# A change to a kernel

A Trainium2 kernel in raw Bass. Each change is traced through the code before it is run; then its result is given, and at the end why.

## The inputs

From the reference program:

~~~python
D_MODEL = 1024
BATCH = 1
SEQ = 512
DEPTH = 1
D_MIX = D_MODEL
D_A = D_MIX // 2
D_B = D_MIX - D_A
N_HEADS_A = 8
HEAD_DIM_A = D_A // N_HEADS_A
N_GROUPS_B = 8
GROUP_DIM_B = D_B // N_GROUPS_B
CHUNK = 128
CONV_WIDTH = 31
D_IN = 2 * D_A + 2 * D_B
D_FF = -(-8 * D_MODEL // (3 * 256)) * 256
N_MOD = 6
EPS = 1e-6
DEPTH_2 = 2
HEAD_DIM = 64
FOX_HEADS = 8
NSA_HEADS = 8
NSA_KV_GROUPS = 2
NSA_GROUP_SIZE = NSA_HEADS // NSA_KV_GROUPS
CMP_BLOCK = 32
CMP_STRIDE = 16
SLC_BLOCK = 64
N_SELECT = 16
WINDOW = 512
Q_BLOCK = 128
POOL_WINDOWS = (2, 4, 8, 16)
POOL_GROUP = D_MODEL // len(POOL_WINDOWS)
FFN_HIDDEN = -(-8 * D_MODEL // (3 * 256)) * 256
RMS_EPS = 1e-6
NEG_INF = -1e30
BIG = 1e30
N_EVEN = (DEPTH_2 + 1) // 2
N_ODD = DEPTH_2 // 2
MIX_WIDTH = (FOX_HEADS + NSA_HEADS) * HEAD_DIM
KV_DIM = NSA_KV_GROUPS * HEAD_DIM
IN_COLS = sum(IN_SIZES)
_drawn_inputs = setup_inputs
def setup_inputs(seed=0):
    out = dict(first_inputs(seed))
    for name, value in second_inputs(seed + 1).items():
        if name != "x":
            out[name + "_2"] = value
    return out
def setup_inputs(seed=0):
    import zlib
    import numpy as np
    out = dict(_drawn_inputs(seed))
    spreads = {}
    factors = {'b_in': 4.644, 'a_ln_g': 4.483, 'a_ln_b': 8.0, 'b_conv_b': 4.27, 'b_gn_b': 6.684}
    for name, (base, spread) in spreads.items():
        noise = np.random.default_rng([zlib.crc32(name.encode()), seed]).standard_normal(out[name].shape)
        drawn = base * np.exp(spread * noise) if base else spread * noise
        out[name] = __import__('jax').numpy.asarray(drawn.astype(out[name].dtype))
    for name, factor in factors.items():
        out[name] = (out[name] * factor).astype(out[name].dtype)
    return out
~~~

## The kernel

This version passes the check below. Parts that the changes do not touch are left out, as marked.

~~~python
from contextlib import ExitStack
import numpy as np
import concourse.bass as bass
from concourse import mybir
F32 = mybir.dt.float32
F32R = mybir.dt.float32r
ALU = mybir.AluOpType
ACT = mybir.ActivationFunctionType
P = 128
S = 512
D = 1024
C = D // P
TC = S // P
DA = D // 2
# ... lines 15 to 20 left out
KH = CF // 2
# ... lines 22 to 31 left out
COL = {}
_at = 0
for _n, _w in _SIZES:
    COL[_n] = _at
    _at += _w
NVEC = _at
ADA_N = 8
ADA_A = 2 * C
ADA_B = (ADA_N - 4) * C
ADA_C = 2 * C
PER = ADA_B // 16
R_P1 = ADA_A // 4
# ... lines 44 to 49 stand in the diff
    _r += G[_n]
    _b += 0 if _n == "pool" else 4 * G[_n]
    _o += 8 if _n == "pool" else (2 if _n.startswith("ffo") else 4) * G[_n]
def build_program(nc, xT, vec, ada_w, w_in, w_out, ffi, ffo, ln_rows, ws, bs, att_w, att_out, bf, pe, w1, w2,
                  pool_w, f2i, f2o, outT):
    ctx = ExitStack()
    with ctx:
        def sb(name, shape, dt=F32):
            return ctx.enter_context(nc.sbuf_tensor(name, shape, dt))
        def sem(name):
            return ctx.enter_context(nc.semaphore(name))
        RAW = [sb(f"raw{i}", [P, KH * P]) for i in range(4)]
        WH = [sb(f"w_hi{i}", [P, KH * P], F32R) for i in range(2)]
# ... lines 63 to 68 stand in the diff
        VEC = sb("vec_sb", [P, NVEC])
        MOD = sb("mod", [P, 64])
        GS = sb("gs", [P, 3, C])
        PG = sb("pool_gs", [P, C])
        CACT = sb("c_act", [P, C])
        IDN = sb("ident", [P, P])
        ONE = sb("ones", [P, P])
        STAT = sb("stat", [P, 16])
        NHALF = sb("nhalf", [P, 4])
        ACC = TMP2[:, 0, :]
        DG = TMP2[:, 1, :]
        LX, LA, LE, NG = TMP[0:NH, 0, :], TMP[0:NH, 1, :], TMP2[0:NH, 0, :], TMP2[0:3 * NH, 1, :]
        PS = [ctx.enter_context(nc.psum_tensor(f"bank{i}", [P, S], F32)) for i in range(2)]
        QB = ctx.enter_context(nc.psum_tensor("bank23", [P, 2, S], F32))
# ... lines 83 to 89 stand in the diff
                return life.enter_context(nc.sbuf_tensor(name, shape, dt))
            U = lb("u_act", [P, CA, S])
            V = lb("v_act", [P, CA, S])
            Y = lb("y_pad", [P, CA, S + TAPS - 1])
# ... lines 94 to 106 left out
            AAC = lb("ada_acc", [P, ADA_N - 2, D])
            AWB = lb("ada_w", [P, 4, D])
            R8 = SIG[0:GB, :]
        with ExitStack() as life:
            def lb2(name, shape, dt=F32):
                return life.enter_context(nc.sbuf_tensor(name, shape, dt))
            with ExitStack() as sub:
                W1B = sub.enter_context(nc.sbuf_tensor("w1b", [P, 2, CMPB, P], F32))
            AH = lb2("ao_hi", [P, C, S], F32R)
            AL = lb2("ao_lo", [P, C, S], F32R)
# ... lines 117 to 149 left out
            AST = lb2("att_stat", [P, 3, 40])
        with ExitStack() as life:
            def lb3(name, shape, dt=F32):
                return life.enter_context(nc.sbuf_tensor(name, shape, dt))
# ... lines 154 to 159 stand in the diff
            PCS = life.enter_context(nc.sbuf_tensor("pool_cs", [P, 2, S + 16], F32))
            PINV = life.enter_context(nc.sbuf_tensor("pool_inv", [P, 4, 16], F32))
            PIN = life.enter_context(nc.sbuf_tensor("pool_in", [P, C, S], F32))
            PTM = life.enter_context(nc.sbuf_tensor("pool_tmp", [P, 2, S], F32))
        ld = [sem(f"raw_loaded{i}") for i in range(4)]
        whi, wlo, mm = sem("w_hi_ready"), sem("w_lo_ready"), sem("block_multiplied")
        ev = [sem(f"bank{i}_evacuated") for i in range(2)]
        raw_used = sem("raw_block_used")
        ld_ada = [sem(f"ada_block_loaded{i}") for i in range(4)]
        ada_used = sem("ada_block_added")
        ld_late = [sem(f"late_ada_loaded{i}") for i in range(2)]
        late_mul, late_used = sem("late_ada_multiplied"), sem("late_ada_added")
        ada_mul = sem("ada_block_multiplied")
        ada_sum = sem("ada_vector_summed")
        ld_x, ld_vec, ld_ln, ld_ws, ld_bs, ld_att = (sem(n) for n in (
            "x_loaded", "vec_loaded", "ln_loaded", "ws_loaded", "bs_loaded", "att_const_loaded"))
        const_ready, pool_chain, c_ready, mod_ready = (sem(n) for n in (
            "const_ready", "pool_chain", "c_ready", "mod_ready"))
        store_done = sem("store_done")
        ld_small = sem("att_vectors_loaded")
        wait_held = sem("wait_held")
        x_ready = sem("x_final")
        n_ms = sem("norm_mean_square")
        n_rs = sem("norm_power")
        n_dg = sem("norm_diagonal")
        n_rb = sem("norm_broadcast")
        n_sq = sem("norm_squares")
        n_used = sem("norm_squares_summed")
        n_acc = sem("norm_running_sum")
# ... lines 189 to 194 stand in the diff
                self.sq, self.used, self.acc, self.t, self.hi, self.lo = at
# ... lines 196 to 203 stand in the diff
            nj[k] = Norm(q + 1, at, counts[2])
            at = [a + b for a, b in zip(at, counts)]
        def split_hi(n, par, s, kc, rnd, first=False):
            nc.scalar.wait_ge(ld[s], 16 * (rnd + 1))
            if not first:
                nc.scalar.wait_ge(mm, n - 1)
            nc.scalar.activation(WH[par][:, 0:kc * P], RAW[s][:, 0:kc * P], ACT.Copy).then_inc(whi, 1)
        def split_lo(n, par, s, kc):
            nc.vector.wait_ge(whi, n + 1)
            nc.vector.tensor_tensor(WL[par][:, 0:kc * P], RAW[s][:, 0:kc * P],
                                    WH[par][:, 0:kc * P].bitcast(F32), ALU.subtract).then_inc(wlo, 1)
# ... lines 215 to 227 left out
        def phase_splits(name, eng, step, evac):
            kc, nxt = kc_of(name), follow(name)
            uniform = nxt is not None and nxt[0] == kc
            def body(g, last):
                for t in range(4):
                    n = N0[name] + 4 * g + t
                    if t < 2:
                        step(n + 2, t % 2, t + 2, kc, ROUND[name] + g)
                    elif not last:
                        step(n + 2, t % 2, t - 2, kc, ROUND[name] + g + 1)
                    elif nxt is not None:
                        step(n + 2, t % 2, t - 2, nxt[0], nxt[1])
                    evac(g, t)
            groups(eng, G[name], uniform, body)
        def act_step(n, par, s, kc, rnd):
            split_hi(n, par, s, kc, rnd)
        def dve_step(n, par, s, kc, rnd):
            split_lo(n, par, s, kc)
        def block(n, par, kc, hi, lo, k0, bank, start, stop, ready=None, between=None):
            pe_ = nc.tensor
            pe_.wait_ge(wlo, n + 1)
            for k in range(kc):
                if ready is not None:
                    pe_.wait_ge(n_lo, ready + k + 1)
                w_h, w_l = WH[par][:, k * P:(k + 1) * P], WL[par][:, k * P:(k + 1) * P]
                pe_.matmul(bank[:, :], w_h, hi[:, k0 + k, :], start=start and k == 0, stop=False)
                pe_.matmul(bank[:, :], w_h, lo[:, k0 + k, :], start=False, stop=False)
                last = pe_.matmul(bank[:, :], w_l, hi[:, k0 + k, :], start=False, stop=stop and k == kc - 1)
                if between is not None and k < kc - 1:
                    between(k)
            last.then_inc(mm, 1)
        def pe_phase(name, hi, lo, ready):
            with nc.tensor.Fori(0, G[name]) as g:
                for t in range(4):
# ... lines 262 to 267 stand in the diff
                    if t % 2 == 0:
                        nc.tensor.wait_ge(ev[t // 2], O0[name] // 2 + g)
                    nc.tensor.wait_ge(hid_ready, KH * (t % 2 + 1))
                    block(N0[name] + 4 * g + t, t % 2, KH, FH, FL, KH * (t % 2), PS[t // 2],
                          t % 2 == 0, t % 2 == 1)
        def pe_sum(nj_):
            nc.tensor.wait_ge(n_acc, nj_.acc_end)
            for i in range(TC):
                m = nc.tensor.matmul(NS[:, i:i + 1], ACC[:, i * P:(i + 1) * P], ONE[:, 0:1], start=True, stop=True)
            m.then_inc(n_used, 1)
# ... lines 278 to 297 stand in the diff
            return M[:, k, :]
        def act_squares(nj_, K, src, ready, dst):
            for k in range(K):
                ready(k)
                nc.scalar.activation(dst(k), src(k), ACT.Square).then_inc(n_sq, 1)
        def pool_sum(nj_, K, sq):
            nc.gpsimd.wait_ge(n_sq, nj_.sq + 1)
            for k in range(1, K):
                nc.gpsimd.wait_ge(n_sq, nj_.sq + k + 1)
                if k > 1:
                    nc.gpsimd.wait_ge(n_acc, nj_.acc + k - 1)
                nc.gpsimd.tensor_tensor(ACC, sq(k), sq(0) if k == 1 else ACC, ALU.add).then_inc(n_acc, 1)
        def act_parts(nj_, K, k0=0, shift=None):
            for k in range(K):
                nc.scalar.wait_ge(n_t, nj_.t + k + 1)
                if shift is None:
                    nc.scalar.activation(HH[:, k0 + k, :], TMP[:, k % 2, :], ACT.Copy).then_inc(n_hi, 1)
                else:
                    nc.scalar.activation(HH[:, k0 + k, :], TMP[:, k % 2, :], ACT.Identity,
                                         bias=shift(k)).then_inc(n_hi, 1)
        def dve_parts(nj_, K, src, gain, k0=0, shift=None):
            nc.vector.wait_ge(n_rb, nj_.count)
            def low(k):
                nc.vector.wait_ge(n_hi, nj_.hi + k + 1)
                hi = HH[:, k0 + k, :].bitcast(F32)
                if shift is None:
                    nc.vector.tensor_tensor(HL[:, k0 + k, :], TMP[:, k % 2, :], hi, ALU.subtract).then_inc(n_lo, 1)
                else:
                    nc.vector.scalar_tensor_tensor(HL[:, k0 + k, :], TMP[:, k % 2, :], shift(k), hi, ALU.add,
                                                   ALU.subtract).then_inc(n_lo, 1)
            for k in range(K):
                if k >= 2:
                    nc.vector.wait_ge(n_lo, nj_.lo + k - 1)
                nc.vector.scalar_tensor_tensor(TMP[:, k % 2, :], src(k), gain(k), RB[:, :], ALU.mult,
                                               ALU.mult).then_inc(n_t, 1)
                if k >= 1:
                    low(k - 1)
            low(K - 1)
        def vcol(name, k):
            return VEC[:, COL[name] + k:COL[name] + k + 1]
        def dve_clear_acc(nj_):
            nc.vector.memset(ACC, 0.0).then_inc(n_acc, 1)
        def dve_gated(nj_, name, m, b, gate0):
            cnt = O0[name] // 2
            nc.vector.wait_ge(mm, m[1])
            nc.vector.scalar_tensor_tensor(X[:, bass.ds(m[0], 1), :], PS[b][:, :].rearrange("p (a s) -> p a s", a=1),
                                           MOD[:, bass.ds(gate0 + m[0], 1)], X[:, bass.ds(m[0], 1), :],
                                           ALU.mult, ALU.add).then_inc(ev[b], 1)
            nc.vector.wait_ge(n_sq, nj_.sq + m[0] + 1)
            nc.vector.wait_ge(n_acc, nj_.acc + m[0] + 1)
            nc.vector.tensor_tensor(ACC, ACC, TMP[:, b, :], ALU.add).then_inc(n_acc, 1)
# ... lines 349 to 367 stand in the diff
                nc.vector.wait_ge(n_t, nj_.t + k + 1)
                nc.vector.tensor_tensor(X[:, k, :], X[:, k, :], TMP[:, k % 2, :], ALU.add).then_inc(xs, 1)
            for k in range(C):
                if k >= 2:
                    nc.vector.wait_ge(xs, k - 1)
                nc.vector.tensor_tensor(TMP[:, k % 2, :], M[:, k, :], RB[:, :], ALU.mult).then_inc(n_t, 1)
# ... lines 374 to 380 stand in the diff
            if t % 2 == 0:
                nc.scalar.wait_ge(mm, N0[name] + 4 * g + t + 1)
                nc.scalar.activation(TMP[:, t // 2, :], PS[0][:, :], ACT.Silu).then_inc(ev[0], 1)
            else:
# ... lines 385 to 390 stand in the diff
                nc.vector.wait_ge(mm, N0[name] + 4 * g + t + 1)
                nc.vector.wait_ge(ev[0], o + 1)
                nc.vector.wait_ge(wlo, N0[name] + 4 * g + t + 2)
                nc.vector.tensor_tensor(TMP2[:, t // 2, :], TMP[:, t // 2, :], PS[1][:, :],
                                        ALU.mult).then_inc(ev[1], 1)
                nc.vector.wait_ge(s["hid_hi"], j + 1)
                nc.vector.tensor_tensor(FL[:, bass.ds(j, 1), :], TMP2[:, t // 2:t // 2 + 1, :],
                                        FH[:, bass.ds(j, 1), :].bitcast(F32), ALU.subtract).then_inc(s["hid_lo"], 1)
        j1 = {k: sem("p1_" + k) for k in (
            "y", "vt", "vtc", "bn", "bna", "msv", "rsv", "ln1", "ln", "conv", "gm", "xc", "sq", "var", "v32", "sd", "rc",
            "r8t", "r8", "gb", "gx", "yb", "sp", "ya1", "ya")}
        a5 = {k: sem("a5_" + k) for k in (
            "xf", "abs", "ex", "lnx", "lf", "cs", "cr", "ctc", "ngt", "ngc", "hc", "g0", "g1t", "g1", "kc2", "kcf",
            "vcf", "vct", "vctc", "vt", "vtc")}
        a6 = {k: sem("a6_" + k) for k in (
# ... lines 406 to 416 left out
        def _(sp):
# ... lines 418 to 479 left out
        def _(pool):
# ... lines 481 to 506 left out
            with pool.Fori(0, ADA_N - 4) as j:
                acc = AAC[:, bass.ds(2 + j, 1), :].rearrange("p a n -> p (a n)")
# ... lines 509 to 529 left out
            for i in range(ADA_C):
                w, acc = LW[:, i % 2, :], LACC[:, i // C, :]
# ... lines 532 to 573 left out
            pool.memset(STAT[:, 15:16], 0.0).then_inc(const_ready, 1)
            for r, q in (("r1", "q1"), ("r2", "q2")):
                pool_rsqrt(nj[r])
                if q == "q2":
                    for w in range(4):
                        chain(pool.iota(PINV[:, w, :], pattern=[[1, 16]], base=1, channel_multiplier=0,
                                        allow_small_or_imprecise_dtypes=True))
# ... lines 581 to 588 stand in the diff
                        pool.wait_ge(p10["cs"], k + 1)
                        if k >= 2:
                            pool.wait_ge(p10["in"], k - 1)
# ... lines 592 to 599 stand in the diff
            def ada_sums(j, bank, sem_, count):
                pe_.wait_ge(sem_, count)
                for k in range(C):
                    acc = (AAC[:, j, :] if j < ADA_N - 2 else LACC[:, j - ADA_N + 2, :])[:, k * P:(k + 1) * P]
                    m = pe_.matmul(bank[:, C * j + k:C * j + k + 1], acc, ONE[:, 0:1],
# ... lines 605 to 607 left out
            pe_sum(nj["n1"])
# ... lines 609 to 710 left out
            def lin_step(name, j, k, first=None, last=None):
                t, n = j % 2, N0[name] + j
                hi, lo = (AH, AL) if name == "att_out" else (HH, HL)
# ... lines 714 to 718 left out
                w_h, w_l = WH[t][:, k * P:(k + 1) * P], WL[t][:, k * P:(k + 1) * P]
# ... lines 720 to 845 left out
            for j in range(C):
                if j < 2:
                    lin_step("att_out", j, 3, False, False)
                    lin_step("att_out", j, 7, False, True)
                else:
                    for k in range(C):
# ... lines 852 to 865 stand in the diff
                for mo in range(2):
                    o = 2 * gr + mo
                    pe_.wait_ge(ev[mo], O0["pool"] // 2 + gr)
                    for k in range(2):
                        m = pe_.matmul(PS[mo][:, :], RAW[gr][:, (2 * mo + k) * P:(2 * mo + k + 1) * P],
                                       PIN[:, 2 * gr + k, :], start=(k == 0), stop=(k == 1))
                    if mo == 0:
                        m.then_inc(p10["d"], 1)
# ... lines 874 to 882 stand in the diff
        @blk.scalar
        def _(act):
            act.wait_ge(ld_vec, 16)
            act.activation(CACT[:, :], VEC[:, COL["c"]:COL["c"] + C], ACT.Silu).then_inc(c_ready, 1)
            act.wait_ge(ld_x, 16)
            act_squares(nj["n1"], C, lambda k: X[:, k, :], lambda k: None, sq_p1)
            split_hi(0, 0, 0, C, R_P1, first=True)
            split_hi(1, 1, 1, C, R_P1, first=True)
            act_parts(nj["n1"], C, shift=lambda k: MOD[:, k:k + 1])
            def ada_products(i0, n):
                for i in range(i0, i0 + n):
                    act.wait_ge(ld_ada[i % 4], 16 * (i // 4 + 1))
                    act.activation(AWB[:, i % 4, :], AWB[:, i % 4, :], ACT.Copy,
                                   scale=CACT[:, i % C:i % C + 1]).then_inc(ada_mul, 1)
# ... lines 897 to 932 left out
            for c in range(CA):
                act.wait_ge(j1["gx"], c + 1)
                act.activation(CV[:, c, :], CV[:, c, :], ACT.Silu, bias=vcol("gn_b", c),
                               scale=vcol("gn_g", c)).then_inc(j1["yb"], 1)
# ... lines 937 to 1005 left out
            def exp(it, x):
# ... lines 1007 to 1013 left out
                else:
                    L = (i + 1) * P
                    for half in range(2):
# ... lines 1017 to 1019 left out
                        col = 2 * x + half
# ... lines 1021 to 1025 left out
            for p in range(5):
                it = p - 1
                for sl in range(SLOTS):
                    if p == 0:
                        cmp_tail(sl)
                    else:
                        if sl == 0:
# ... lines 1033 to 1035 left out
                            act.activation(FVT[:, :, :], TB[:, 0, :].rearrange("p (a b) -> p a b", a=TC),
                                           ACT.Copy).then_inc(a6["fvc"], 1)
# ... lines 1038 to 1042 left out
                            out_hi(it, 0)
                    if sl % 4 == 0:
                        if sl and p < 4:
                            att_block(4 * p + sl // 4 - 1)
# ... lines 1047 to 1067 stand in the diff
                    act.wait_ge(p10["d"], gr + 1)
                else:
# ... lines 1070 to 1081 stand in the diff
            dve.memset(AAC[:, 0:2, :], 0.0).then_inc(mod_ready, 1)
            dve.wait_ge(mod_ready, 1)
            dve.wait_ge(c_ready, 1)
            for i in range(ADA_A):
# ... lines 1086 to 1089 left out
                dve.scalar_tensor_tensor(AAC[:, j, :], RAW[i % 4][:, 0:D], CACT[:, k:k + 1], AAC[:, j, :], ALU.mult,
                                         ALU.add).then_inc(raw_used, 1)
# ... lines 1092 to 1099 left out
            def gain(slot, scale0, norm):
                return dve.scalar_tensor_tensor(GS[:, slot, :], MOD[:, scale0:scale0 + C], 1.0,
                                                VEC[:, COL[norm]:COL[norm] + C], ALU.add, ALU.mult)
# ... lines 1103 to 1106 left out
            done = [0]
            def tap():
                c, k = taps[done[0]]
                w = VEC[:, COL["conv_w"] + TAPS * c + k:COL["conv_w"] + TAPS * c + k + 1]
                acc = PS[6 + k % 2][:, :]
# ... lines 1112 to 1188 left out
            dve.tensor_tensor(PG[:, :], VEC[:, COL["pool_s"]:COL["pool_s"] + C],
                              VEC[:, COL["norm_g2"] + 40:COL["norm_g2"] + 48], ALU.mult).then_inc(mod_ready, 1)
# ... lines 1191 to 1205 left out
            dve.wait_ge(ff[0]["hid_lo"], CF)
            dve.wait_ge(ada_sum, ADA_N)
            dve.tensor_tensor(MOD[:, 48:64], PS[5][:, 48:64], VEC[:, COL["ada_b"] + 48:COL["ada_b"] + 64], ALU.add).then_inc(mod_ready, 1)
            dve.wait_ge(mod_ready, 9)
            gain(2, 56, "normf").then_inc(mod_ready, 1)
            dve.wait_ge(mod_ready, 10)
            dve_clear_acc(nj["nf"])
            phase_splits("ffo0", dve, dve_step, lambda g, t: dve_gated(
                nj["nf"], "ffo0", (2 * g + t // 2, N0["ffo0"] + 4 * g + t + 1), t // 2, 40) if t % 2 else None)
            dve_diag(nj["nf"], D)
            dve.wait_ge(n_rb, nj["nf"].count)
            for k in range(C):
                if k >= 2:
                    dve.wait_ge(xs[0], k - 1)
                dve.scalar_tensor_tensor(TMP[:, k % 2, :], X[:, k, :], GS[:, 2, k:k + 1], RB[:, :], ALU.mult,
# ... lines 1221 to 1227 stand in the diff
                done_n = N0["att5"] + 4 * g + t + 1
                if (g, t) == (0, 0):
                    dve.wait_ge(ev[0], O0["att5"] // 2 + 1)
                    dve.scalar_tensor_tensor(LA, LX, -1.0, LX, ALU.mult, ALU.max).then_inc(a5["abs"], 1)
                    dve.memset(LF[:, :], 1.0).then_inc(a5["lf"], 1)
                    dve.wait_ge(a5["lnx"], 1)
                    dve.scalar_tensor_tensor(LE, LX, 0.0, LA, ALU.min, ALU.subtract).then_inc(a5["lf"], 1)
                    dve.wait_ge(a5["lf"], 2)
                    dve.tensor_tensor_scan(LF[:, :], ONES_ROW, LE, 0.0, ALU.mult, ALU.add).then_inc(a5["cs"], 1)
                elif t in (2, 3) and g == 0:
                    kv = t - 2
                    dve.wait_ge(mm, done_n)
# ... lines 1240 to 1276 left out
            def score(it, x):
# ... lines 1278 to 1296 left out
                else:
                    L = (i + 1) * P
                    for half in range(2):
                        bias = MSK[:, S - L:S] if kind == "fox" else ALB[:, half, S - L:S]
                        col = 2 * x + half
                        dve.tensor_tensor_reduce(halves(SC, X_ % 4)[half][:, 0:L], QB[:, half, 0:L], bias, -1.0, 3.0e38,
                                                 ALU.add, ALU.min, AST[:, 0, col:col + 1]).then_inc(a6["sc"], 1)
            def norm(it, x):
# ... lines 1305 to 1327 left out
                else:
# ... lines 1329 to 1331 left out
                    gate = {"fox": 0, "slc": 2, "win": 3}[kind]
                    for half in range(2):
                        sc = halves(SC, X_ % 4)[half][:, 0:L]
                        col = 2 * x + half
# ... lines 1336 to 1341 left out
            for p in range(5):
                it = p - 1
                for sl in range(SLOTS):
# ... lines 1345 to 1355 left out
                    if sl % 4 == 0:
                        if sl and p < 4:
                            att_block(4 * p + sl // 4 - 1)
# ... lines 1359 to 1388 stand in the diff
                if k >= 2:
                    dve.wait_ge(p10["e"], k - 1)
                dve.tensor_tensor_scan(PCS[:, k % 2, 16:], ONE[:, 0:1].to_broadcast([P, S]), PUT[:, k, :], 0.0,
                                       ALU.mult, ALU.add).then_inc(p10["cs"], 1)
            def pool_mean(k):
# ... lines 1394 to 1396 left out
                dve.tensor_tensor(PTM[:, k % 2, 0:16], PTM[:, k % 2, 0:16], PINV[:, k // 2, :], ALU.mult).then_inc(p10["h"], 1)
                dve.scalar_tensor_tensor(PIN[:, k, 16:], PTM[:, k % 2, 16:], 0.5 ** (k // 2 + 1), PUT[:, k, 16:],
                                         ALU.mult, ALU.subtract)
                dve.wait_ge(p10["h"], k + 1)
                dve.tensor_tensor(PIN[:, k, 0:16], PTM[:, k % 2, 0:16], PUT[:, k, 0:16], ALU.subtract).then_inc(p10["in"], 1)
            pool_u(0)
            for k in range(C):
                if k + 1 < C:
                    pool_u(k + 1)
                pool_scan(k)
                if k >= 1:
# ... lines 1408 to 1423 stand in the diff
            dve_add_normed(nj["r4"], xs[4])
def _blocks(w):
    k, m = w.shape
# ... lines 1427 to 1431 left out
def _layout(a):
    w = a["w_in"][0]
    u, v, val, gate = (_blocks(w[:, i * DA:(i + 1) * DA]) for i in range(4))
# ... lines 1435 to 1483 left out
~~~

## The check

Each version is built for the chip and then run in the instruction-level simulator with its race detector on. The run must end, and the outputs must be finite and agree with the reference within bounds. A version can fail by a data race, a semaphore race, a deadlock, NaN or inf, wrong values, a read of memory that it has not written, or a refusal by the build. The simulator fills memory that was never written with NaN and refuses most reads of bytes that still belong to an earlier tile.

## Change 1, to the kernel above

~~~diff
--- before.py
+++ after.py
@@ -44,6 +44,7 @@
 G = {"w_out": 2, "ffi0": 11, "ffo0": 4, "att5": 2, "att6": 4, "att_out": 2, "ffi1": 11, "ffo1": 4,
      "pool": 1, "ffi2": 11, "ffo2": 4}
 ROUND, N0, O0 = {}, {}, {}
+LAG = 3
 _r, _b, _o = R_P1 + 4, 16, 2 + 16
 for _n in ("w_out", "ffi0", "ffo0", "att5", "att6", "att_out", "ffi1", "ffo1", "pool", "ffi2", "ffo2"):
     ROUND[_n], N0[_n], O0[_n] = _r, _b, _o
@@ -63,6 +64,8 @@
         WL = [sb(f"w_lo{i}", [P, KH * P], F32R) for i in range(2)]
         X = sb("x_res", [P, C, S])
         HH = sb("h_hi", [P, C, S], F32R)
+        with ExitStack() as sub:
+            HS = sub.enter_context(nc.sbuf_tensor("h_scratch", [P, C, S], F32))
         HL = sb("h_lo", [P, C, S], F32R)
         TMP = sb("tmp", [P, 2, S])
         TMP2 = sb("tmp2", [P, 2, S])
@@ -83,7 +86,7 @@
         TB = ctx.enter_context(nc.psum_tensor("bank45", [P, 2, S], F32))
         PS += [QB[:, 0, :], QB[:, 1, :], TB[:, 0, :], TB[:, 1, :]]
         PS += [ctx.enter_context(nc.psum_tensor(f"bank{i}", [P, S], F32)) for i in (6, 7)]
-        NS, RB = PS[6], PS[7]
+        NS, RB, RB2 = PS[6], PS[7], PS[5]
         PAD = sb("pad_to_row", [P, 24])
         with ExitStack() as life:
             def lb(name, shape, dt=F32):
@@ -154,6 +157,9 @@
             FH = lb3("hid_hi", [P, CF, S], F32R)
             FL = lb3("hid_lo", [P, CF, S], F32R)
             M = lb3("m_out", [P, C, S])
+            RQ = M[:, 0, :]
+            SXM, SMM = HS[:, 6, :], HS[:, 7, :]
+            TXM, TMM = HS[:, 2:4, :], HS[:, 4:6, :]
             LW, LACC = (M[:, 4 * i:4 * i + 4, :].rearrange("p (r a) s -> p r (a s)", r=2) for i in range(2))
         with ExitStack() as life:
             PUT = life.enter_context(nc.sbuf_tensor("pool_u", [P, C, S], F32))
@@ -189,6 +195,11 @@
         n_t = sem("normed_chunk")
         n_hi = sem("normed_chunk_hi")
         n_lo = sem("normed_chunk_lo")
+        n_xm = sem("x_times_m")
+        n_xms = sem("x_times_m_summed")
+        n_mms = sem("m_squares_summed")
+        n_st = sem("next_mean_square_steps")
+        rq_ready = sem("token_scale_in_sbuf")
         class Norm:
             def __init__(self, count, at, n_acc_):
                 self.count = count
@@ -196,8 +207,8 @@
                 self.acc_end = at[2] + n_acc_
         kinds = (("n1", C, 1, C - 1, C, C, C), ("na", CA, 1, CA - 1, CA, CA, CA), ("nb", CA, 1, CA - 1, CA, CA, CA),
                  ("n2", C, 1, C + 1, C, C, C), ("nf", C, 1, C + 1, C, 0, 0), ("q0", C, 1, C - 1, C, C, C),
-                 ("r1", 0, 1, C + 1, C, 0, 0), ("q1", C, 1, C - 1, C, C, C), ("r2", 0, 1, C + 1, C, 0, 0),
-                 ("q2", C, 1, C - 1, 0, 0, 0), ("r3", 0, 1, C + 1, C, 0, 0), ("q3", C, 1, C - 1, C, C, C),
+                 ("r1", 0, 1, C + 1, C, 0, 0), ("q1", 0, 1, 0, 0, C, C), ("r2", 0, 1, C + 1, C, 0, 0),
+                 ("q2", 0, 1, 0, 0, 0, 0), ("r3", 0, 1, C + 1, C, 0, 0), ("q3", 0, 1, 0, 0, C, C),
                  ("r4", 0, 1, C + 1, C, 0, 0))
         nj, at = {}, [0] * 6
         for q, (k, *counts) in enumerate(kinds):
@@ -262,6 +273,38 @@
                     nc.tensor.wait_ge(ev[t % 2], O0[name] // 2 + 2 * g + t // 2)
                     block(N0[name] + 4 * g + t, t % 2, C, hi, lo, 0, PS[t % 2], True, True,
                           ready if t == 0 else None)
+        def pe_phase_renewed(name, q):
+            pe_, n = nc.tensor, N0[name]
+            def part(t, k):
+                w_h, w_l = WH[t][:, k * P:(k + 1) * P], WL[t][:, k * P:(k + 1) * P]
+                pe_.matmul(PS[t][:, :], w_h, HH[:, k, :], start=k == 0, stop=False)
+                pe_.matmul(PS[t][:, :], w_h, HL[:, k, :], start=False, stop=False)
+                return pe_.matmul(PS[t][:, :], w_l, HH[:, k, :], start=False, stop=k == C - 1)
+            for step in range(C + LAG):
+                if step < C:
+                    if step == 0:
+                        pe_.wait_ge(ev[0], O0[name] // 2)
+                        pe_.wait_ge(wlo, n + 1)
+                    pe_.wait_ge(n_lo, q.lo + step + 1)
+                    m = part(0, step)
+                    if step == C - 1:
+                        m.then_inc(mm, 1)
+                if step >= LAG:
+                    if step == LAG:
+                        pe_.wait_ge(ev[1], O0[name] // 2)
+                        pe_.wait_ge(wlo, n + 2)
+                    m = part(1, step - LAG)
+                if step == 5:
+                    pe_bcast_next(q)
+            m.then_inc(mm, 1)
+            def later(g, t):
+                nc.tensor.wait_ge(ev[t % 2], O0[name] // 2 + 2 * g + t // 2)
+                block(N0[name] + 4 * g + t, t % 2, C, HH, HL, 0, PS[t % 2], True, True)
+            for t in (2, 3):
+                later(0, t)
+            with nc.tensor.Fori(1, G[name]) as g:
+                for t in range(4):
+                    later(g, t)
         def pe_down(name, hid_ready):
             with nc.tensor.Fori(0, G[name]) as g:
                 for t in range(4):
@@ -278,20 +321,48 @@
         def pe_bcast(nj_):
             nc.tensor.wait_ge(n_dg, nj_.count)
             nc.tensor.matmul(RB[:, :], ONE[:, :], DG, start=True, stop=True).then_inc(n_rb, 1)
+        def pe_sum_cross(nj_, js):
+            nc.tensor.wait_ge(n_xms, 9 * js + 9)
+            nc.tensor.wait_ge(n_mms, 9 * js + 9)
+            for a, acc in enumerate((SXM, SMM)):
+                for i in range(TC):
+                    m = nc.tensor.matmul(NS[:, 4 + 4 * a + i:5 + 4 * a + i], acc[:, i * P:(i + 1) * P], ONE[:, 0:1],
+                                         start=True, stop=True)
+            m.then_inc(n_used, 1)
+        def pe_bcast_next(nj_):
+            nc.tensor.wait_ge(n_dg, nj_.count)
+            nc.tensor.matmul(RB2[:, :], ONE[:, :], DG, start=True, stop=True).then_inc(n_rb, 1)
         def dve_mean(nj_, width):
             nc.vector.wait_ge(n_used, nj_.used + 1)
             nc.vector.tensor_scalar(STAT[:, 0:4], NS[:, 0:4], 1.0 / width, EPS, ALU.mult, ALU.add).then_inc(n_ms, 1)
         def dve_diag(nj_, width, mean=True):
             if mean:
                 dve_mean(nj_, width)
+            diag(nj_, 4)
+        def diag(nj_, col):
             nc.vector.wait_ge(n_rs, nj_.count)
             nc.vector.tensor_tensor(DG.rearrange("p (i t) -> p i t", i=TC),
                                     IDN[:, :].rearrange("p (i t) -> p i t", i=1).to_broadcast([P, TC, P]),
-                                    STAT[:, 4:8].rearrange("p (i t) -> p i t", t=1).to_broadcast([P, TC, P]),
+                                    STAT[:, col:col + 4].rearrange("p (i t) -> p i t", t=1).to_broadcast([P, TC, P]),
                                     ALU.mult).then_inc(n_dg, 1)
+        def dve_next_mean(nj_, js):
+            v = nc.vector
+            v.wait_ge(n_used, nj_.used + 1)
+            v.tensor_tensor(STAT[:, 0:4], STAT[:, 4:8], NS[:, 8:12], ALU.mult).then_inc(n_st, 1)
+            v.wait_ge(n_st, 4 * js + 1)
+            v.scalar_tensor_tensor(STAT[:, 0:4], NS[:, 4:8], 2.0, STAT[:, 0:4], ALU.mult, ALU.add).then_inc(n_st, 1)
+            v.wait_ge(n_st, 4 * js + 2)
+            v.tensor_tensor(STAT[:, 0:4], STAT[:, 0:4], STAT[:, 4:8], ALU.mult).then_inc(n_st, 1)
+            v.wait_ge(n_st, 4 * js + 3)
+            v.scalar_tensor_tensor(STAT[:, 8:12], STAT[:, 0:4], 1.0 / D, STAT[:, 8:12], ALU.mult,
+                                   ALU.add).then_inc(n_ms, 1)
+            v.sem_inc(n_st, 1)
         def pool_rsqrt(nj_):
             nc.gpsimd.wait_ge(n_ms, nj_.count)
             nc.gpsimd.tensor_tensor(STAT[:, 4:8], STAT[:, 0:4], NHALF[:, 0:4], ALU.pow).then_inc(n_rs, 1)
+        def pool_rsqrt_next(nj_):
+            nc.gpsimd.wait_ge(n_ms, nj_.count)
+            nc.gpsimd.tensor_tensor(STAT[:, 12:16], STAT[:, 8:12], NHALF[:, 0:4], ALU.pow).then_inc(n_rs, 1)
         def sq_p1(k):
             return (U if k < CA else V)[:, k % CA, :]
         def sq_m(k):
@@ -349,19 +420,34 @@
         def act_gated(nj_, name, m, b, half):
             nc.scalar.wait_ge(ev[b], O0[name] // 2 + half + 1)
             nc.scalar.activation(TMP[:, b:b + 1, :], X[:, bass.ds(m, 1), :], ACT.Square).then_inc(n_sq, 1)
-        def act_m(nj_, name, m, b, done, gain, sqscale=None):
+        def act_m(nj_, name, m, b, done, gain, js):
             nc.scalar.wait_ge(mm, done)
             nc.scalar.activation(M[:, bass.ds(m, 1), :], PS[b][:, :].rearrange("p (a s) -> p a s", a=1), ACT.Copy,
                                  scale=gain)
             nc.scalar.wait_ge(n_acc, nj_.acc + m)
-            if sqscale is None:
+            if js is None:
                 nc.scalar.activation(TMP[:, b, :], PS[b][:, :], ACT.Square).then_inc(ev[b], 1)
             else:
-                nc.scalar.activation(TMP[:, b, :], PS[b][:, :], ACT.Square, scale=sqscale).then_inc(ev[b], 1)
-        def dve_m(nj_, name, m, b, half):
+                nc.scalar.activation(TMP[:, b, :], PS[b][:, :], ACT.Square)
+                nc.scalar.wait_ge(n_mms, 9 * js + m + 1)
+                nc.scalar.activation(TMM[:, b, :], PS[b][:, :], ACT.Square, scale=gain).then_inc(ev[b], 1)
+        def dve_clear_cross(js):
+            nc.vector.memset(SXM, 0.0).then_inc(n_xms, 1)
+            nc.vector.memset(SMM, 0.0).then_inc(n_mms, 1)
+        def dve_cross(m, b, js):
+            nc.vector.tensor_tensor(TXM[:, b:b + 1, :], M[:, bass.ds(m, 1), :], X[:, bass.ds(m, 1), :],
+                                    ALU.mult).then_inc(n_xm, 1)
+            nc.vector.wait_ge(n_mms, 9 * js + m + 1)
+            nc.vector.tensor_tensor(SMM, SMM, TMM[:, b, :], ALU.add).then_inc(n_mms, 1)
+            nc.vector.wait_ge(n_xm, 8 * js + m + 1)
+            nc.vector.wait_ge(n_xms, 9 * js + m + 1)
+            nc.vector.tensor_tensor(SXM, SXM, TXM[:, b, :], ALU.add).then_inc(n_xms, 1)
+        def dve_m(nj_, name, m, b, half, js):
             nc.vector.wait_ge(ev[b], O0[name] // 2 + half + 1)
             nc.vector.wait_ge(n_acc, nj_.acc + m + 1)
             nc.vector.tensor_tensor(ACC, ACC, TMP[:, b, :], ALU.add).then_inc(n_acc, 1)
+            if js is not None:
+                dve_cross(m, b, js)
         def dve_add_normed(nj_, xs):
             nc.vector.wait_ge(n_rb, nj_.count)
             def add(k):
@@ -374,7 +460,36 @@
                 if k >= 1:
                     add(k - 1)
             add(C - 1)
-        ff = [{k: sem(f"ffn{j}_{k}") for k in ("hid_hi", "hid_lo")} for j in range(3)]
+        def dve_renew(r, q, js, xs, gain, use):
+            dve_diag(r, D)
+            nc.vector.wait_ge(n_rb, r.count)
+            for k in range(C):
+                if k >= 2:
+                    nc.vector.wait_ge(xs, k - 1)
+                nc.vector.tensor_tensor(TMP[:, k % 2, :], M[:, k, :], RB[:, :], ALU.mult).then_inc(n_t, 1)
+                nc.vector.wait_ge(n_t, r.t + k + 1)
+                nc.vector.tensor_tensor(X[:, k, :], X[:, k, :], TMP[:, k % 2, :], ALU.add).then_inc(xs, 1)
+                if k == 2:
+                    dve_next_mean(q, js)
+                if k == 4:
+                    diag(q, 12)
+                if gain is not None and k >= 1:
+                    use(k - 1)
+            if gain is not None:
+                use(C - 1)
+        def dve_low(q, xs, gain):
+            def use(k):
+                nc.vector.wait_ge(n_hi, q.hi + k + 1)
+                nc.vector.scalar_tensor_tensor(HL[:, k, :], X[:, k, :], gain(k), HH[:, k, :].bitcast(F32), ALU.mult,
+                                               ALU.subtract).then_inc(n_lo, 1)
+            return use
+        def act_renewed(q, js, xs, gain):
+            for k in range(C):
+                nc.scalar.wait_ge(xs, k + 1)
+                nc.scalar.activation(HH[:, k, :], X[:, k, :], ACT.Copy, scale=gain(k)).then_inc(n_hi, 1)
+            nc.scalar.wait_ge(n_rb, q.count)
+            nc.scalar.activation(RQ, RB2[:, :], ACT.Copy).then_inc(rq_ready, 1)
+        ff = [{k: sem(f"ffn{j}_{k}") for k in ("gate", "silu", "hid", "hid_hi", "hid_lo")} for j in range(3)]
         xs = [sem(f"x_renewed{j}") for j in range(5)]
         def act_ffi(name, s, g, t):
             j, o = 2 * g + t // 2, O0[name] // 2 + 2 * g + t // 2
@@ -385,6 +500,32 @@
                 nc.scalar.wait_ge(ev[1], o + 1)
                 nc.scalar.activation(FH[:, bass.ds(j, 1), :], TMP2[:, t // 2:t // 2 + 1, :],
                                      ACT.Copy).then_inc(s["hid_hi"], 1)
+        def act_ffi_scaled(name, s, g, t):
+            j = 2 * g + t // 2
+            if t % 2 == 0:
+                nc.scalar.wait_ge(s["gate"], j + 1)
+                nc.scalar.activation(TMP[:, t // 2, :], TMP[:, t // 2, :], ACT.Silu).then_inc(s["silu"], 1)
+            else:
+                nc.scalar.wait_ge(s["hid"], j + 1)
+                nc.scalar.activation(FH[:, bass.ds(j, 1), :], TMP2[:, t // 2:t // 2 + 1, :],
+                                     ACT.Copy).then_inc(s["hid_hi"], 1)
+        def dve_ffi_scaled(name, s, g, t, rq):
+            j = 2 * g + t // 2
+            nc.vector.wait_ge(mm, N0[name] + 4 * g + t + 1)
+            if t % 2 == 0:
+                nc.vector.wait_ge(rq_ready, rq)
+                nc.vector.tensor_tensor(TMP[:, t // 2, :], PS[0][:, :], RQ, ALU.mult).then_inc(ev[0], 1)
+                nc.vector.sem_inc(s["gate"], 1)
+            else:
+                nc.vector.wait_ge(s["silu"], j + 1)
+                nc.vector.wait_ge(wlo, N0[name] + 4 * g + t + 2)
+                nc.vector.tensor_tensor(TMP2[:, t // 2, :], TMP[:, t // 2, :], PS[1][:, :],
+                                        ALU.mult).then_inc(ev[1], 1)
+                nc.vector.wait_ge(ev[1], O0[name] // 2 + j + 1)
+                nc.vector.tensor_tensor(TMP2[:, t // 2, :], TMP2[:, t // 2, :], RQ, ALU.mult).then_inc(s["hid"], 1)
+                nc.vector.wait_ge(s["hid_hi"], j + 1)
+                nc.vector.tensor_tensor(FL[:, bass.ds(j, 1), :], TMP2[:, t // 2:t // 2 + 1, :],
+                                        FH[:, bass.ds(j, 1), :].bitcast(F32), ALU.subtract).then_inc(s["hid_lo"], 1)
         def dve_ffi(name, s, g, t):
             j, o = 2 * g + t // 2, O0[name] // 2 + 2 * g + t // 2
             if t % 2 == 1:
@@ -581,8 +722,7 @@
                     for w in range(4):
                         chain(pool.tensor_scalar(PINV[:, w, :], PINV[:, w, :], float(2 ** (w + 1)), None, ALU.min))
                     pool.memset(PCS[:, :, 0:16], 0.0).then_inc(p10["z"], 1)
-                pool_sum(nj[q], C, sq_m)
-                pool_rsqrt(nj[q])
+                pool_rsqrt_next(nj[q])
                 if q == "q2":
                     for k in range(C):
                         w = 2 ** (k // 2 + 1)
@@ -592,8 +732,7 @@
                         pool.tensor_tensor(PTM[:, k % 2, :], PCS[:, k % 2, 16:], PCS[:, k % 2, 16 - w:16 - w + S],
                                            ALU.subtract).then_inc(p10["e"], 1)
             pool_rsqrt(nj["r3"])
-            pool_sum(nj["q3"], C, sq_m)
-            pool_rsqrt(nj["q3"])
+            pool_rsqrt_next(nj["q3"])
             pool_rsqrt(nj["r4"])
         @blk.tensor
         def _(pe_):
@@ -852,14 +991,13 @@
                         lin_step("att_out", j, k)
             pe_sum(nj["r1"])
             pe_bcast(nj["r1"])
-            pe_sum(nj["q1"])
-            pe_bcast(nj["q1"])
-            pe_phase("ffi1", HH, HL, nj["q1"].lo)
+            pe_sum_cross(nj["q1"], 0)
+            pe_phase_renewed("ffi1", nj["q1"])
             pe_down("ffo1", ff[1]["hid_lo"])
             pe_sum(nj["r2"])
             pe_bcast(nj["r2"])
-            pe_sum(nj["q2"])
-            pe_bcast(nj["q2"])
+            pe_sum_cross(nj["q2"], 1)
+            pe_bcast_next(nj["q2"])
             for gr in range(4):
                 pe_.wait_ge(ld[gr], 16 * (ROUND["pool"] + 1))
                 pe_.wait_ge(p10["in"], 2 * gr + 2)
@@ -874,9 +1012,8 @@
                 m.then_inc(raw_used, 1)
             pe_sum(nj["r3"])
             pe_bcast(nj["r3"])
-            pe_sum(nj["q3"])
-            pe_bcast(nj["q3"])
-            pe_phase("ffi2", HH, HL, nj["q3"].lo)
+            pe_sum_cross(nj["q3"], 2)
+            pe_phase_renewed("ffi2", nj["q3"])
             pe_down("ffo2", ff[2]["hid_lo"])
             pe_sum(nj["r4"])
             pe_bcast(nj["r4"])
@@ -1047,21 +1184,19 @@
                         elif sl == 0 and p:
                             att_block(4 * p - 1)
             out_hi(3, 1)
-            def m_phase(name, r, norm_col):
+            def m_phase(name, r, norm_col, js=None):
                 if name.startswith("ffo"):
                     phase_splits(name, act, act_step, lambda g, t: act_m(
                         nj[r], name, 2 * g + t // 2, t // 2, N0[name] + 4 * g + t + 1,
-                        VEC[:, bass.ds(COL["norm_g2"] + norm_col + 2 * g + t // 2, 1)]) if t % 2 else None)
+                        VEC[:, bass.ds(COL["norm_g2"] + norm_col + 2 * g + t // 2, 1)], js) if t % 2 else None)
                 else:
                     phase_splits(name, act, act_step, lambda g, t: act_m(
                         nj[r], name, 4 * g + t, t % 2, N0[name] + 4 * g + t + 1,
-                        VEC[:, bass.ds(COL["norm_g2"] + norm_col + 4 * g + t, 1)]))
-            m_phase("att_out", "r1", 8)
-            act_squares(nj["q1"], C, lambda k: X[:, k, :], lambda k: act.wait_ge(xs[1], k + 1), sq_m)
-            act_parts(nj["q1"], C)
-            phase_splits("ffi1", act, act_step, lambda g, t: act_ffi("ffi1", ff[1], g, t))
-            m_phase("ffo1", "r2", 24)
-            act_squares(nj["q2"], C, lambda k: X[:, k, :], lambda k: act.wait_ge(xs[2], k + 1), sq_m)
+                        VEC[:, bass.ds(COL["norm_g2"] + norm_col + 4 * g + t, 1)], js))
+            m_phase("att_out", "r1", 8, 0)
+            act_renewed(nj["q1"], 0, xs[1], lambda k: vcol("norm_g2", 16 + k))
+            phase_splits("ffi1", act, act_step, lambda g, t: act_ffi_scaled("ffi1", ff[1], g, t))
+            m_phase("ffo1", "r2", 24, 1)
             for o in range(C):
                 gr, mo = divmod(o, 2)
                 if mo == 0:
@@ -1070,12 +1205,13 @@
                     act.wait_ge(raw_used, ADA_A + gr + 1)
                 act.activation(M[:, o, :], PS[mo][:, :], ACT.Copy, scale=PG[:, o:o + 1])
                 act.wait_ge(n_acc, nj["r3"].acc + o)
-                act.activation(TMP[:, mo, :], PS[mo][:, :], ACT.Square, scale=vcol("pool_s", o)).then_inc(ev[mo], 1)
+                act.activation(TMP[:, mo, :], PS[mo][:, :], ACT.Square, scale=vcol("pool_s", o))
+                act.wait_ge(n_mms, 18 + o + 1)
+                act.activation(TMM[:, mo, :], PS[mo][:, :], ACT.Square, scale=PG[:, o:o + 1]).then_inc(ev[mo], 1)
             split_hi(N0["ffi2"], 0, 0, C, ROUND["ffi2"])
             split_hi(N0["ffi2"] + 1, 1, 1, C, ROUND["ffi2"])
-            act_squares(nj["q3"], C, lambda k: X[:, k, :], lambda k: act.wait_ge(xs[3], k + 1), sq_m)
-            act_parts(nj["q3"], C)
-            phase_splits("ffi2", act, act_step, lambda g, t: act_ffi("ffi2", ff[2], g, t))
+            act_renewed(nj["q3"], 2, xs[3], lambda k: vcol("norm_g2", 48 + k))
+            phase_splits("ffi2", act, act_step, lambda g, t: act_ffi_scaled("ffi2", ff[2], g, t))
             m_phase("ffo2", "r4", 56)
         @blk.vector
         def _(dve):
@@ -1221,7 +1357,10 @@
                                          ALU.mult).then_inc(n_t, 1)
                 dve.wait_ge(n_t, nj["nf"].t + k + 1)
                 dve.tensor_scalar(X[:, k, :], TMP[:, k % 2, :], MOD[:, 48 + k:49 + k], None, ALU.add).then_inc(xs[0], 1)
-            dve_diag(nj["q0"], D)
+            dve_mean(nj["q0"], D)
+            dve.wait_ge(n_ms, nj["q0"].count)
+            dve.tensor_copy(STAT[:, 8:12], STAT[:, 0:4])
+            dve_diag(nj["q0"], D, mean=False)
             dve.wait_ge(xs[0], C)
             dve_parts(nj["q0"], C, lambda k: X[:, k, :], lambda k: vcol("norm_g2", k))
             def evac5(g, t):
@@ -1359,30 +1498,27 @@
                         elif sl == 0 and p:
                             att_block(4 * p - 1)
             out_lo(3, 1)
-            def m_phase(name, r):
+            def m_phase(name, r, js=None):
                 dve_clear_acc(nj[r])
+                if js is not None:
+                    dve_clear_cross(js)
                 if name.startswith("ffo"):
-                    phase_splits(name, dve, dve_step, lambda g, t: dve_m(nj[r], name, 2 * g + t // 2, t // 2, g) if t % 2 else None)
-                else:
-                    phase_splits(name, dve, dve_step, lambda g, t: dve_m(nj[r], name, 4 * g + t, t % 2, 2 * g + t // 2))
-            m_phase("att_out", "r1")
-            dve_diag(nj["r1"], D)
-            dve_add_normed(nj["r1"], xs[1])
-            dve_diag(nj["q1"], D)
-            dve.wait_ge(xs[1], C)
-            dve_parts(nj["q1"], C, lambda k: X[:, k, :], lambda k: vcol("norm_g2", 16 + k))
-            phase_splits("ffi1", dve, dve_step, lambda g, t: dve_ffi("ffi1", ff[1], g, t))
+                    phase_splits(name, dve, dve_step, lambda g, t: dve_m(nj[r], name, 2 * g + t // 2, t // 2, g, js) if t % 2 else None)
+                else:
+                    phase_splits(name, dve, dve_step, lambda g, t: dve_m(nj[r], name, 4 * g + t, t % 2, 2 * g + t // 2, js))
+            m_phase("att_out", "r1", 0)
+            g1_ = lambda k: vcol("norm_g2", 16 + k)
+            dve_renew(nj["r1"], nj["q1"], 0, xs[1], g1_, dve_low(nj["q1"], xs[1], g1_))
+            phase_splits("ffi1", dve, dve_step, lambda g, t: dve_ffi_scaled("ffi1", ff[1], g, t, 1))
             dve.wait_ge(ff[1]["hid_lo"], CF)
-            m_phase("ffo1", "r2")
-            dve_diag(nj["r2"], D)
-            dve_add_normed(nj["r2"], xs[2])
-            dve_diag(nj["q2"], D)
+            m_phase("ffo1", "r2", 1)
+            dve_renew(nj["r2"], nj["q2"], 1, xs[2], None, None)
             dve.wait_ge(xs[2], C)
             dve.wait_ge(n_rb, nj["q2"].count)
             dve.wait_ge(p10["z"], 1)
             dve.reciprocal(PINV[:, :, :], PINV[:, :, :]).then_inc(p10["inv"], 1)
             def pool_u(k):
-                dve.scalar_tensor_tensor(PUT[:, k, :], X[:, k, :], vcol("norm_g2", 32 + k), RB[:, :], ALU.mult,
+                dve.scalar_tensor_tensor(PUT[:, k, :], X[:, k, :], vcol("norm_g2", 32 + k), RB2[:, :], ALU.mult,
                                          ALU.mult).then_inc(p10["u"], 1)
             def pool_scan(k):
                 dve.wait_ge(p10["u"], k + 1)
@@ -1408,16 +1544,14 @@
                     pool_mean(k - 1)
             pool_mean(C - 1)
             dve_clear_acc(nj["r3"])
+            dve_clear_cross(2)
             for o in range(C):
-                dve_m(nj["r3"], "pool", o, o % 2, o // 2)
+                dve_m(nj["r3"], "pool", o, o % 2, o // 2, 2)
             split_lo(N0["ffi2"], 0, 0, C)
             split_lo(N0["ffi2"] + 1, 1, 1, C)
-            dve_diag(nj["r3"], D)
-            dve_add_normed(nj["r3"], xs[3])
-            dve_diag(nj["q3"], D)
-            dve.wait_ge(xs[3], C)
-            dve_parts(nj["q3"], C, lambda k: X[:, k, :], lambda k: vcol("norm_g2", 48 + k))
-            phase_splits("ffi2", dve, dve_step, lambda g, t: dve_ffi("ffi2", ff[2], g, t))
+            g3_ = lambda k: vcol("norm_g2", 48 + k)
+            dve_renew(nj["r3"], nj["q3"], 2, xs[3], g3_, dve_low(nj["q3"], xs[3], g3_))
+            phase_splits("ffi2", dve, dve_step, lambda g, t: dve_ffi_scaled("ffi2", ff[2], g, t, 2))
             dve.wait_ge(ff[2]["hid_lo"], CF)
             m_phase("ffo2", "r4")
             dve_diag(nj["r4"], D)
~~~

### Trace

1. Hunks in order.
- Constant `LAG = 3`.
- `HS` opened and closed just before `HL`, same shape.
- `RB2 = PS[5]`.
- `RQ = M[:, 0, :]`; `SXM, SMM` = `HS` rows 6, 7; `TXM, TMM` = rows 2:4, 4:6.
- Semaphores `n_xm, n_xms, n_mms, n_st, rq_ready`.
- `kinds` rows q1, q2, q3 lose squares, acc and t counts.
- `pe_phase_renewed`, `pe_sum_cross` (NS columns 4..11), `pe_bcast_next`, `diag(col)`, `dve_next_mean`, `pool_rsqrt_next` (STAT 12:16).
- `act_m`, `dve_m`, `dve_clear_cross`, `dve_cross`.
- `dve_renew`, `dve_low`, `act_renewed`.
- `ff` semaphores `gate`, `silu`, `hid`; `act_ffi_scaled`, `dve_ffi_scaled`.
- Pool, PE, ACT and DVE streams use these; STAT 8:12 is seeded at q0.

2. `HS` over `HL`. The inner stack closes before `HL` opens, as with `W1B` before `AH`, so `HS` row k is `HL` row k. Does a scratch row meet a live `HL` row? For js=1, `dve_clear_cross(1)` follows the last `nc.vector.wait_ge(mm, N0[name] + 4 * g + t + 1)` with g=10, t=3, so PE has read `HL` for all 44 blocks. In the renewal, `use(2)` runs at k=3, after `dve_next_mean` at k=2, which waits `n_used`; PE raised that only after `n_xms` and `n_mms` reached 9*js+9 and after reading rows 6 and 7. No overlap. For js=0 the attention lines before the clear are left out; the DVE's `out_lo(3, 1)` comes first.

3. Cross-sum counts. `n_mms`: clear gives 1, add m gives m+2, eight adds give 9. ACT waits `9 * js + m + 1` before writing `TMM[b]`: at m=0 it needs the clear, at m=3 add 2, at m=7 add 6. The last reader of that slot was m-2. `TXM[b]` at m is free, since at m-1 the DVE waited `n_xms` m, which is add m-2. `n_xm` is 8 per js. The pool loop waits `18 + o + 1`, matching 9*2. All agree.

4. Norm counters. q1 now has `(0, 1, 0, 0, C, C)`: one `n_used` from `pe_sum_cross`, eight `n_hi` from `act_renewed`, eight `n_lo` from `dve_low`, and nothing on `n_sq`, `n_acc`, `n_t`. q2 has only `n_used`. `n_ms`, `n_rs`, `n_dg` and `n_rb` each still advance once per norm. Consistent.

5. Arithmetic. STAT 8:12 holds mean(X^2)+EPS from q0. With s in STAT 4:8, the steps form s*(s*sum(M^2) + 2*sum(XM))/D plus the old value. That is the mean square of X + sM. NS 4:8 is XM, 8:12 is MM, matching `4 + 4 * a + i`. The pool branch squares with PG, the scale of M. Leaving the token scale out of HH and multiplying both gate and value outputs by `RQ` is the same function. STAT column 15 was set to 0 by a Pool memset and is now overwritten by `pool_rsqrt_next`; any reader of it is in left-out lines.

6. Does `dve_next_mean` meet a same-engine hazard? Each step waits `n_st` 4js+1, +2, +3. The closing `v.sem_inc(n_st, 1)` only pads the count to 4js+4; at js=1 the first wait is 5, met only by the new op. No data rests on that bare increment.

7. PE order. Does `pe_phase_renewed` deadlock? Step 5 needs `n_lo` +6, thus `use(5)` at k=6, and `n_dg` of q, issued at k=4, which waits Pool's `n_rs`, which waits `n_ms` from k=2, which waits `pe_sum_cross`, issued before the phase. No cycle. Block 0 increments `mm` at step 7, block 1 after step 10 with `part(1, 7)`. Block 0 uses PS[0], block 1 PS[1], the broadcast PS[5]: separate banks. `later(0, 2)` waits `ev[0]` at O0/2+1, the evacuation of block 0.

8. `RB2` and `RQ`. ACT copies RB2 after `n_rb`. M row 0 was last read by the DVE at k=0, before `diag(q, 12)`. `RQ` is overwritten by `act_m` at m=0 only after the ffo block that needs `hid_lo` 22, so all RQ reads are over. DG at TMP2 row 1 is rewritten at t=3, after `rq_ready`. All closed.

9. X reads in `dve_cross` at js=1: `use(7)` waited `n_hi`, which ACT raised after `xs` 8. At js=2 `dve.wait_ge(xs[2], C)` stands. Ordered.

10. The gated half, `dve_ffi_scaled`, t=0, j=0:
`nc.vector.tensor_tensor(TMP[:, t // 2, :], PS[0][:, :], RQ, ALU.mult).then_inc(ev[0], 1)`
`nc.vector.sem_inc(s["gate"], 1)`
ACT then does `nc.scalar.wait_ge(s["gate"], j + 1)` and `Silu` of `TMP[:, 0, :]` in place. Does `gate` at 1 show that the product has landed? The increment attached to the product goes to `ev[0]`; `gate` is raised by a separate instruction with no wait between. The Trainium skill's PSUM page says semaphore ops run on the sequencer, which waits only for earlier instructions to be dispatched, so a standalone increment is not a completion signal.

11. Can another wait order it? ACT before t=0 does `split_hi(N0+2)`, waiting `ld` and `mm` N0+1, which is PE's block 0 and not the DVE product. ACT never waits on `ev[0]` in this phase. The product streams 512 fp32 elements from PSUM, several hundred ns, while `gate` may rise at dispatch. At t=2 (TMP row 1) it is the same, at g=5 and g=10 too: `gate` at j+1 while product j is in flight. So ACT's read and write of TMP row 0 are unordered with the DVE's write.

12. The other half: `s["hid"]` is attached to the RQ multiply itself; `silu` to the activation; the in-place TMP2 multiply waits `ev[1]` at O0/2+j+1. TMP row reuse at j+2 is ordered by that `ev[1]` wait. These close.

13. Unattached writes: the `TMP` square in `act_m` has no increment, but a later ACT engine instruction carries `ev[b]`, and the skill gives ACT a strict FIFO queue with engine-attached updates firing on completion. The q0 `tensor_copy` to STAT 8:12 is covered the same way by later DVE engine instructions. Neither is like step 10, where the signal is a sequencer op.

14. Weighing. Counts, banks, overlays and algebra agree. The one open place is `gate`: a bare `sem_inc` after the product, with ACT's Silu relying on it alone, first met at j=0 of ffi1. If the simulator treats that increment as following completion, the version would pass; by the stated rule it does not. The forecast is a data race on TMP between the DVE product and the ACT Silu.

Verdict before the run: it fails with a data race (chance of passing: 36 in 100).

### Result

The version failed with a data race.

~~~text
RaceCondition: Single-core race (core 0)
READ(tmp) without proper synchronization with prior op WRITE(tmp) which is DVE instruction #969, but this READ is only synchronized with DVE instructions through #967.
Prior Instruction I-8085 : DVE TensorTensor wait:S[token_scale_in_sbuf]>=1 out=[dt.float32@tmp_set:[[1024, 128], [1, 512]]] in=[dt.float32@bank0_set:[[512, 128], [1, 512]], dt.float32@m_out_set:[[4096, 128], [1, 512]]] op=AluOpType.mult  update:S[bank0_evacuated]++1
Current Instruction I-5944 : ACT Activation wait:S[ffn1_gate]>=R[Activation_tmp_5941] out=[dt.float32@tmp_set:[[1024, 128], [1, 512]]] in=[dt.float32@tmp_set:[[1024, 128], [1, 512]], 0, 1, 0] func=ActivationFunctionType.Silu  update:S[ffn1_silu]++1
~~~

## Trying a fix

Step 10 found this fault: DVE #969, I-8085, is the product updating `bank0_evacuated`; ACT I-5944 waits on `ffn1_gate`, ordering only through #967. ACT must wait on the product's own `ev[0]` count. This also cures ffn2; bare `n_st` guards no data.

~~~diff
--- before.py
+++ after.py
@@ -490,5 +490,5 @@
             nc.scalar.wait_ge(n_rb, q.count)
             nc.scalar.activation(RQ, RB2[:, :], ACT.Copy).then_inc(rq_ready, 1)
-        ff = [{k: sem(f"ffn{j}_{k}") for k in ("gate", "silu", "hid", "hid_hi", "hid_lo")} for j in range(3)]
+        ff = [{k: sem(f"ffn{j}_{k}") for k in ("silu", "hid", "hid_hi", "hid_lo")} for j in range(3)]
         xs = [sem(f"x_renewed{j}") for j in range(5)]
         def act_ffi(name, s, g, t):
@@ -504,5 +504,5 @@
             j = 2 * g + t // 2
             if t % 2 == 0:
-                nc.scalar.wait_ge(s["gate"], j + 1)
+                nc.scalar.wait_ge(ev[0], O0[name] // 2 + j + 1)
                 nc.scalar.activation(TMP[:, t // 2, :], TMP[:, t // 2, :], ACT.Silu).then_inc(s["silu"], 1)
             else:
@@ -516,5 +516,4 @@
                 nc.vector.wait_ge(rq_ready, rq)
                 nc.vector.tensor_tensor(TMP[:, t // 2, :], PS[0][:, :], RQ, ALU.mult).then_inc(ev[0], 1)
-                nc.vector.sem_inc(s["gate"], 1)
             else:
                 nc.vector.wait_ge(s["silu"], j + 1)
~~~

Product j raises `ev[0]` to `O0[name] // 2 + j + 1` on completion, so Silu starts after TMP is written. The next DVE increment follows its wait on `silu`, hence follows ACT's wait, so no semaphore race should appear. No space is added. A wrong bank count would deadlock, but PE's waits use the same base. The main risk is a second fault in an overlay or in left-out lines, which the first one hid. Chance of passing: 77 in 100.

The patched version passed the check.

The pass confirms that waiting on the product's own `ev[0]` count closes the reported race and creates no deadlock or semaphore race in the check; the patched version was not run on a chip. The patch cures the fault and adds no order beyond what Silu needs. It gives up only the `gate` semaphores. The three hunks ran together, so the run does not test the removal of `gate` alone. The sentence of the try that a wrong bank count would deadlock holds only for a count that is too high; one that is too low would let Silu start before the product has landed, which is the race again.

## Why change 1 failed

The deciding rule is on the Trainium skill's PSUM page: semaphore ops run on the sequencer, which waits for earlier instructions to be dispatched, not completed.

In the kernel before the change, `act_ffi` had ACT read `PS[0]` directly after its wait on `mm`, so no such DVE product existed. By the same rule a chip would be exposed: ACT could read old or half-written `TMP`.

The trace in hindsight. The forecast of the trace was right, and by the reported cause. Steps 10 and 11 decided it: a standalone increment, and no other ACT wait on `ev[0]`. Step 1 is false where it says rows "q1, q2, q3 lose squares, acc and t counts": q2's t count was already 0, so only q1 and q3 lose it (C to 0). The 36 for passing was high, given the rule cited in step 10; the message settles that the checker does not treat that increment as completion. The patched version keeps the bare `v.sem_inc(n_st, 1)` of step 6 and the unattached square of step 13, and it passed. Step 2's js=0 case leaned partly on left-out attention lines.

To carry over. When a change hands a buffer to another engine through a semaphore, check that the increment proves the write complete: it is attached to the engine instruction that writes the buffer, or to a later engine instruction on the same in-order engine as in step 13, or it comes after a wait on that write's completion, or it is on or after an explicit drain of that engine behind the write. A bare `sem_inc` after the write, with no such wait and no drain between, proves only dispatch.
